# A change to a kernel

A Trainium2 kernel in Tile. Each change is traced through the code before it is run; then its result is given, and at the end why.

## The inputs

From the reference program:

~~~python
D_MODEL = 1024
BATCH = 1
SEQ = 512
DEPTH = 1
CHUNK = 64
QBLK = 128
N_MIXERS = 4
N_MEM = 256
ATT_HEADS = 16
ATT_HD = D_MODEL // ATT_HEADS
ML_HEADS = 4
ML_DK = D_MODEL // 2 // ML_HEADS
ML_DV = D_MODEL // ML_HEADS
GLA_HEADS = 4
GLA_DK = D_MODEL // 2 // GLA_HEADS
GLA_DV = D_MODEL // GLA_HEADS
GLA_RANK = 16
GLA_TAU = 16.0
XA_HEADS = 4
XA_HD = D_MODEL // XA_HEADS
D_FF = 2816
CONV_W = 3
DN_ALPHA = (2.0 * DEPTH) ** 0.25
DN_BETA = (8.0 * DEPTH) ** -0.25
LN_EPS = 1e-5
RMS_EPS = 1e-6
FOX_F_BIAS = 2.0
ML_F_BIAS = 3.0
SB_IN = 3 * D_MODEL
FOX_IN = 3 * D_MODEL + ATT_HEADS
ML_WIDTHS = [ML_HEADS * ML_DK, ML_HEADS * ML_DK, ML_HEADS * ML_DV, ML_HEADS * ML_DV, ML_HEADS, ML_HEADS]
GLA_WIDTHS = [GLA_HEADS * GLA_DK, GLA_HEADS * GLA_DK, GLA_HEADS * GLA_DV, GLA_HEADS * GLA_DV, GLA_RANK]
F32 = jnp.float32
DEPTH_2 = 2
N_A = DEPTH_2 // 2
N_B = DEPTH_2 - N_A
EPS = 1e-6
D_FF_2 = ((8 * D_MODEL + 3 * 256 - 1) // (3 * 256)) * 256
SSM_EXPAND = 2
CONV_W_2 = 4
def setup_inputs(seed=0):
    out = dict(first_inputs(seed))
    for name, value in second_inputs(seed + 1).items():
        if name != "x":
            out[name + "_2"] = value
    return out
def setup_inputs(seed=0):
    import zlib
    import numpy as np
    out = dict(_drawn_inputs(seed))
    spreads = {}
    factors = {'ffn_conv_b': 3.667, 'cmp_pos_k_2': 7.18}
    for name, (base, spread) in spreads.items():
        noise = np.random.default_rng([zlib.crc32(name.encode()), seed]).standard_normal(out[name].shape)
        drawn = base * np.exp(spread * noise) if base else spread * noise
        out[name] = __import__('jax').numpy.asarray(drawn.astype(out[name].dtype))
    for name, factor in factors.items():
        out[name] = (out[name] * factor).astype(out[name].dtype)
    return out
~~~

## The kernel

This version passes the check below. Parts that the changes do not touch are left out, as marked.

~~~python
import math
from contextlib import ExitStack
import numpy as np
import concourse.bass as bass
import concourse.tile as tile
from concourse import mybir
from concourse.masks import make_identity
from concourse._compat import with_exitstack
F32 = mybir.dt.float32
FR = mybir.dt.float32r
BF = mybir.dt.bfloat16
AF = mybir.ActivationFunctionType
ALU = mybir.AluOpType
AX = mybir.AxisListType
P = 128
T = 512
D = 1024
NT = 4
NK = 8
ALPHA = 2.0 ** 0.25
LN_EPS = 1e-5
RMS_EPS = 1e-6
NEG = -1e30
STAG = 5
LEAD = 3.0
MLEAD = 6.0
NL = 4
NRAW, NWH = 4, 6
FFN_GROUPS = (6, 8, 8)
NFF = 22
MOD_ORDER = (0, 1, 2, 3, 4, 5, 12, 13, 6, 7, 8, 9, 10, 11)
COLS = {}
def _col_layout():
    at = 0
    for name, n in (("ln_g", 24), ("ln_b", 24), ("ffn_conv", 132), ("ffn_conv_b", 44),
                    ("npre_mix", 16), ("npre_ffn", 16), ("npost_mix", 16), ("npost_ffn", 16),
                    ("kv_norm", 8), ("mod_b", 96), ("kv_mod_b", 16),
                    ("ssm_conv", 96), ("ssm_conv_b", 24), ("ssm_norm", 16), ("ssm_d", 16)):
        COLS[name] = (at, n)
        at += n
    return at
NCOLS = _col_layout()
class Stream:
    def __init__(self, nc, pool, plan, raw_bufs, hl_bufs, ahead):
        self.nc, self.pool, self.plan = nc, pool, plan
        self.rb, self.hb, self.ahead = raw_bufs, hl_bufs, ahead
        self.at = 0
        self.n_dma = 0
        self.n_split = 0
        self.raw = {}
        self.hl = {}
        self.hook = None
        self.kept = {}
        self.apart = {}
    def _dma(self, i):
        name, ap, w = self.plan[i]
        t = self.pool.tile([P, 1024], F32, name=f"raw{i}", tag="raw", bufs=NRAW)
        self.nc.sync.dma_start(t[:, :w], ap)
        self.raw[i] = t
    def _split(self, i):
        w = self.plan[i][2]
        t = self.raw.pop(i)
        if i in self.apart:
            h, l = [[self.apart[i]() for _ in range(2)] for _ in range(2)]
            for k in range(2):
                sl = slice(k * 512, (k + 1) * 512)
                self.nc.scalar.copy(h[k], t[:, sl])
                self.nc.vector.tensor_sub(l[k], t[:, sl], h[k].bitcast(F32))
            self.hl[i] = (h, l)
            return
        h, l = self.hl[i] = self._pair(i)
        self.nc.scalar.copy(h[:, :w], t[:, :w])
        self.nc.vector.tensor_sub(l[:, :w], t[:, :w], h[:, :w].bitcast(F32))
    def _pair(self, i):
        if i in self.kept:
            return self.kept[i](), self.kept[i]()
        h = self.pool.tile([P, 1024], FR, name=f"wh{i}", tag="wh", bufs=self.hb)
        l = self.pool.tile([P, 1024], FR, name=f"wl{i}", tag="wl", bufs=self.hb)
        return h, l
    def split_part(self, i, k):
        if k == 0:
            self.hl[i] = self._pair(i)
        h, l = self.hl[i]
        sl = slice(k * 512, (k + 1) * 512)
        self.nc.scalar.copy(h[:, sl], self.raw[i][:, sl])
        self.nc.vector.tensor_sub(l[:, sl], self.raw[i][:, sl], h[:, sl].bitcast(F32))
    def fill(self, upto):
        upto = min(upto, len(self.plan) - 1)
        while self.n_split <= upto:
            while self.n_dma <= self.n_split:
                self._dma(self.n_dma)
                self.n_dma += 1
            self._split(self.n_split)
            self.n_split += 1
    def group(self, names, aheads):
        at = self.at
        return [self.take(n, a, at) for n, a in zip(names, aheads)]
    def take(self, name, ahead=None, oldest=None):
        i = self.at
        assert self.plan[i][0] == name, (self.plan[i][0], name)
        upto = i + (self.ahead if ahead is None else ahead)
        self.fill(upto + sum(i < k <= upto for k in self.kept))
        self.at += 1
        oldest = i if oldest is None else oldest
        while self.n_dma < min(self.n_split + self.rb, len(self.plan)):
            self._dma(self.n_dma)
            self.n_dma += 1
        if self.hook and i == oldest:
            self.hook(i)
        return self.hl.pop(i)
def run_gens(*gens):
    live = [[g, float(next(g)), 0.0] for g in gens]
# ... lines 113 to 132 left out
def kernel_body(ctx: ExitStack, tc: tile.TileContext, ins, out, dbg=None):
# ... lines 134 to 139 left out
    bp = ctx.enter_context(tc.tile_pool(name="bp", bufs=1))
    sp = ctx.enter_context(tc.tile_pool(name="sp", bufs=4))
    pp = ctx.enter_context(tc.tile_pool(name="pp", bufs=8, space=bass.MemoryType.PSUM))
    ctx.enter_context(tc.manual_schedule())
    NG, NS = 17, 16
    uid = [0]
    def nm(s):
        uid[0] += 1
        return f"{s}_{uid[0]}"
    def gt(shape=(P, 1024), dt=F32, name="g"):
        return bp.tile(list(shape), dt, name=nm(name), tag="g", bufs=NG)
    def st(shape=(P, 512), dt=F32, name="s"):
        return bp.tile(list(shape), dt, name=nm(name), tag="s", bufs=NS)
    def bank(name="b"):
        return pp.tile([P, 512], F32, name=nm(name), tag="b", bufs=8)
    def small(w, name, bufs=3):
        return sp.tile([P, w], F32, name=nm(name), tag=name, bufs=bufs)
    def xt_pair():
        h = bp.tile([P, NK, T], FR, name=nm("xTh"), tag="xTh", bufs=1)
        l = bp.tile([P, NK, T], FR, name=nm("xTl"), tag="xTl", bufs=1)
        return h, l
    def f(ap):
        return ap.bitcast(F32)
    ident = cp.tile([P, P], F32, name="ident")
    make_identity(nc, ident)
    identb = cp.tile([P, P], BF, name="identb")
    V.tensor_copy(identb, ident)
    sbmask = cp.tile([P, P], BF, name="sbmask")
    G.memset(sbmask, 0.0)
    G.affine_select(out=sbmask, in_=sbmask, compare_op=ALU.is_gt, fill=NEG, base=0,
                    pattern=[[-1, P]], channel_multiplier=1)
    mhalf = cp.tile([P, 1], F32, name="mhalf")
    G.memset(mhalf, -0.5)
    onesr = cp.tile([P, P], FR, name="onesr")
    onesf = onesr.bitcast(F32)
    one = st((P, P), name="one")
    G.memset(one, 1.0)
    V.tensor_copy(onesr, one)
    dtb = cp.tile([32, 2], F32, name="dtb")
    nc.scalar.dma_start(dtb, ins["dtp"])
    sel = cp.tile([64, 32], F32, name="sel")
    nc.scalar.dma_start(sel, ins["sel"])
    cmaskb = cp.tile([P, P], BF, name="cmaskb")
    G.memset(cmaskb, 0.0)
    G.affine_select(out=cmaskb, in_=cmaskb, compare_op=ALU.is_ge, fill=NEG, base=0,
                    pattern=[[1, P]], channel_multiplier=-1)
    cols = cp.tile([P, NCOLS], F32, name="cols")
    nc.scalar.dma_start(cols, ins["cols"])
    def col(name, i, n=1):
        at = COLS[name][0] + i
        return cols[:, at:at + n]
    plan = []
    def add(name, key, w=1024):
        ap = ins[key]
        return [(name, ap[i], w) for i in range(ap.shape[0])]
    w_sbv = add("sbv", "w_sbv")
    w_sbqk = add("sbqk", "w_sbqk")
    plan += w_sbv
    for j in range(8):
        plan += [w_sbqk[j], w_sbqk[8 + j]]
    w_mem = add("mem", "memT")
    w_mk = add("mk", "w_mk")
    kept = [len(plan) + 2, len(plan) + 3]
    plan += w_mk[:2] + w_mem + w_mk[2:] + add("mixo", "w_mixo")
    plan += add("xaq", "w_xaq")
    kept += [len(plan), len(plan) + 1]
    plan += w_mem + add("mv", "w_mv") + add("xao", "w_xao")
    def plan_ffn(up, down, tag):
        u, d = add(tag + "u", up), add(tag + "d", down)
        j0 = 0
        for n in FFN_GROUPS:
            for j in range(j0, j0 + n):
                plan.extend([u[j], u[NFF + j]])
            for h in range(2):
                plan.extend(d[h * 11 + j0 // 2: h * 11 + (j0 + n) // 2])
            j0 += n
    plan_ffn("w_f1u", "w_f1d", "f1")
    w_ssm = {k: add("ssm" + k, "w_ssm" + k, 256 if k == "dt" else 1024) for k in ("dt", "z", "x", "B", "C")}
    plan += [w_ssm["B"][0], w_ssm["dt"][0], w_ssm["C"][0]] + w_ssm["x"][:4]
    for g in range(4):
        plan += w_ssm["z"][4 * g:4 * g + 4]
        if g < 3:
            plan += [w_ssm["B"][g + 1], w_ssm["C"][g + 1]] + w_ssm["x"][4 * g + 4:4 * g + 8]
    plan += add("ssmo", "w_ssmo")
    plan_ffn("w_f2u", "w_f2d", "f2")
    nsaq = add("nsaq", "w_nsaq")
    plan += add("wkv", "w_kv") + add("cmp", "w_cmp") + nsaq[:4] + add("nsag", "w_nsag", 384) + nsaq[4:]
    plan += add("nsao", "w_nsao")
    plan_ffn("w_f3u", "w_f3d", "f3")
    ws = Stream(nc, wp, plan, NRAW, NWH, 2)
    ws.kept = {i: lambda: gt(dt=FR, name="mem") for i in kept}
    def mm3(o, lh, ll, rh, rl, start, stop):
        mm(o, lh, rl, start=start, stop=False)
        mm(o, lh, rh, start=False, stop=False)
        mm(o, ll, rh, start=False, stop=stop)
    def split(psrc, h, l, scale=None):
        if scale is None:
            S.copy(h, psrc)
            V.tensor_sub(l, psrc, f(h))
        else:
            S.mul(h, psrc, scale)
            V.scalar_tensor_tensor(l, psrc, scale, f(h), ALU.mult, ALU.subtract)
    def ws_unit(b, u, x, c0, c1):
        h, l = u
        for k in range(NK):
            sl = slice(k * P, (k + 1) * P)
            mm3(b[:, c0:c1], h[:, sl], l[:, sl], x[0][:, k, c0:c1], x[1][:, k, c0:c1],
                k == 0, k == NK - 1)
    def staggered(names, unit, evac, rest):
        us = ws.group(names, [0] * len(names))
        bs = [bank() for _ in us]
        rest = list(rest)
        for q in range(len(us) + 1):
            while rest and rest[0][0] <= q:
                rest.pop(0)[1]()
                if not rest:
                    ws.fill(ws.at + 1)
            if q < len(us):
                unit[q](us[q], bs[q], (0, 256))
        for q, (u, b) in enumerate(zip(us, bs)):
            unit[q](u, b, (256, 512))
            evac(q, b)
            yield 5.2 if q else 10.4
    def ws_stage(name, n, x, evac, stag=0, tail=None):
        yield n * 5.2
        if stag:
            yield from staggered([name] * stag, [lambda u, b, c: ws_unit(b, u, x, *c)] * stag, evac, tail)
        for q in range(stag, n):
            u = ws.take(name)
            b = bank()
            ws_unit(b, u, x, 0, 512)
            evac(q, b)
            yield 5.2
    def drive(gen):
        for _ in gen:
            pass
    def ts_mm(b, u, kk, kt, t, start, stop):
        h, l = u
        sl = slice(t * P, (t + 1) * P)
        h, l = [p[kk] if isinstance(p, list) else p[:, kk * 512:(kk + 1) * 512] for p in (h, l)]
        mm3(b, kt[0][:, sl], kt[1][:, sl], h, l, start, stop)
    def run_stages(stages, t):
        for lag, what in stages:
            if 0 <= t - lag < NT:
                what(t - lag)
    def tails(stages, *places):
        return [(q, lambda t=NT + i: run_stages(stages, t)) for i, q in enumerate(places)]
    def down(name, kts, half0, half1, stages=(), last=True, final=False, nl=NL, apart=0):
        n = len(kts) // 2
        yield n * 10.4
        nl = min(nl, 2 * n) if last else 0
        units = [(hf, u) for hf in range(2) for u in range(n)]
        bs = [None, None]
        def one(hf, u, w, t):
            for kk in range(2):
                ts_mm(bs[hf][t], w, kk, kts[2 * u + kk], t, u == 0 and kk == 0, u == n - 1 and kk == 1)
        for hf, u in units[:2 * n - nl]:
            if u == 0:
                bs[hf] = [bank() for _ in range(NT)]
            while kts[2 * u] is None or kts[2 * u + 1] is None:
                yield None
            w = ws.take(name)
            for t in range(NT):
                one(hf, u, w, t)
                if u == 0 and hf:
                    half0(t, bs[0][t])
                if t % 2:
                    yield 2.6
        rest = units[2 * n - nl:]
        while any(k is None for k in kts):
            yield None
        if nl:
            for i in range(apart):
                ws.apart[ws.at + nl - 1 - i] = lambda: st(dt=FR, name="wx")
            wl = ws.group([name] * nl, [0] * (nl - 1) + [NWH - nl + apart])
            for hf in range(2):
                bs[hf] = bs[hf] or [bank() for _ in range(NT)]
        early = 0
        for t in range(NT):
            for (hf, u), w in zip(rest, wl if nl else ()):
# ... lines 320 to 333 stand in the diff
            if nl:
                yield 1.3 * nl
    def to_xT(src, t, x, ga, gb):
        sl = slice(t * P, (t + 1) * P)
        x32 = gt((P, NK, P), name="x32")
        bs = [bank() for _ in range(2)]
        for k in range(NK):
            nc.tensor.transpose(bs[k // 4][:, k % 4 * P:(k % 4 + 1) * P], src[:, k * P:(k + 1) * P], ident)
        for i in range(4):
            S.activation(x32[:, i, :], bs[0][:, i * P:(i + 1) * P], AF.Identity, bias=gb(i), scale=ga(i))
        for i in range(4):
            V.tensor_scalar(x32[:, 4 + i, :], bs[1][:, i * P:(i + 1) * P], ga(4 + i), gb(4 + i), ALU.mult, ALU.add)
        for q in range(2):
            ks = slice(4 * q, 4 * q + 4)
            S.copy(x[0][:, ks, sl], x32[:, ks, :])
            V.tensor_sub(x[1][:, ks, sl], x32[:, ks, :], f(x[0][:, ks, sl]))
    def rstd(var, eps, name="rs"):
        ve = small(1, "ve")
        V.tensor_scalar(ve, var, eps, None, ALU.add)
        r = small(1, name)
        G.tensor_tensor(r, ve, mhalf, ALU.pow)
        return r
    def rstd_sum(ss):
        ve = small(1, "ve")
        V.tensor_scalar(ve, ss, 1.0 / D, RMS_EPS, ALU.mult, ALU.add)
        r = small(1, "rs")
        G.tensor_tensor(r, ve, mhalf, ALU.pow)
        return r
    h = [None] * NT
    hsp = tc.dram_tile([T, D], F32, name="hsp")
    modc = cp.tile([P, 112], F32, name="modc")
    modp = [None]
    crow = cp.tile([P, D], F32, name="crow")
    class Mods:
        def __init__(self):
            self.order = [(8 * i + j, k) for i in MOD_ORDER for j in range(8) for k in range(2)]
            self.at, self.loaded, self.limit = 0, 0, 0
            self.raw = []
        def start(self):
            src = ins["c"]
            nc.scalar.dma_start(crow, bass.AP(tensor=src.tensor, offset=src.offset, ap=[[0, P], [1, D]]))
        def _load(self, upto):
            while self.loaded < min(upto, len(self.order)):
                r = st(name="mraw")
                nc.scalar.dma_start(r, ins["w_mod"][self.order[self.loaded]])
                self.raw.append(r)
                self.loaded += 1
        def step(self, n=1):
            for _ in range(n):
                self._step()
        def _step(self):
            if self.at == self.limit:
                return
            if self.at == 0:
                for k in range(2):
                    sl = slice(k * 512, (k + 1) * 512)
                    e = st(name="msig")
                    S.activation(e, crow[:, sl], AF.Sigmoid)
                    V.tensor_mul(crow[:, sl], crow[:, sl], e)
            i, k = self.order[self.at]
            self._load(min(self.at + 3, self.limit))
            r = self.raw.pop(0)
            self.at += 1
            if self.at % 16 == 1:
                modp[0] = sp.tile([P, 8, 2], F32, name=nm("modp"), tag="modp", bufs=2)
            V.scalar_tensor_tensor(r, r, 1.0, crow[:, k * 512:(k + 1) * 512], ALU.mult, ALU.mult,
                                   accum_out=modp[0][:, i % 8, k:k + 1])
            self._load(min(self.at + 3, self.limit))
            if self.at % 16 == 0:
                i -= 7
                bias = col("mod_b", i, 8) if i < 96 else col("kv_mod_b", i - 96, 8)
                m = modc[:, i:i + 8]
                V.tensor_add(m, modp[0][:, :, 0], modp[0][:, :, 1])
                V.tensor_add(m, m, bias)
        def until(self, idx):
            self.limit = (MOD_ORDER.index(idx) + 1) * 16
        def finish(self):
            while self.at < self.limit:
                self._step()
    mods = Mods()
# ... lines 414 to 435 left out
        for hf in range(2):
# ... lines 437 to 442 left out
        t = gt(name="row")
        src = ins[key]
        nc.scalar.dma_start(t, bass.AP(tensor=src.tensor, offset=src.offset + i * D, ap=[[0, P], [1, D]]))
        return t
    stats = {}
    def ln_half(t, b, hf):
        sl = slice(hf * 512, (hf + 1) * 512)
        V.scalar_tensor_tensor(h[t][:, sl], h[t][:, sl], ALPHA, b, ALU.mult, ALU.add)
        if hf == 0:
            stats[t] = small(12, "bst", bufs=5)
        V.bn_stats(stats[t][:, hf * 6:(hf + 1) * 6], h[t][:, sl])
    def ln_stat(t):
        mv = small(2, "mv")
        V.bn_aggr(mv, stats.pop(t))
        stats[t] = mv, rstd(mv[:, 1:2], LN_EPS)
    def ln_norm(t, cut=512):
        mv, r = stats.pop(t)
        xh = gt(name="xh")
        nmr = small(1, "nmr")
        V.scalar_tensor_tensor(nmr, mv[:, 0:1], -1.0, r, ALU.mult, ALU.mult)
        S.activation(xh[:, :cut], h[t][:, :cut], AF.Identity, bias=nmr, scale=r)
        if cut < D:
            V.tensor_scalar(xh[:, cut:], h[t][:, cut:], mv[:, 0:1], r, ALU.subtract, ALU.mult)
        return xh
    x = xt_pair()
    for q in range(4):
        r = wp.tile([P, 1024], F32, name=f"xraw{q}", tag="raw", bufs=NRAW)
        nc.sync.dma_start(r, ins["xT"][:, 2 * q:2 * q + 2, :].rearrange("p k t -> p (k t)"))
        if q == 0:
            ws._dma(0)
            ws.n_dma = 1
        r3 = r.rearrange("p (k t) -> p k t", k=2)
        if q:
            S.copy(x[0][:, 2 * q:2 * q + 2, :], r3)
            V.tensor_sub(x[1][:, 2 * q:2 * q + 2, :], r3, f(x[0][:, 2 * q:2 * q + 2, :]))
            continue
        for k in range(2):
            S.copy(x[0][:, k, :], r3[:, k, :])
            V.tensor_sub(x[1][:, k, :], r3[:, k, :], f(x[0][:, k, :]))
            ws.split_part(0, k)
        ws.n_split = 1
    vs = [gt(name="v") for _ in range(NT)]
    def v_proj():
        yield 8 * 5.2
        for hf in range(2):
            bs = [bank() for _ in range(NT)]
            for u in range(4):
                w = ws.take("sbv")
                for kk in range(2):
                    for t in range(NT):
                        k = 2 * u + kk
                        ts_mm(bs[t], w, kk, (x[0][:, k, :], x[1][:, k, :]), t, k == 0, k == NK - 1)
                yield 5.2
            for t in range(NT):
                S.copy(vs[t][:, hf * 512:(hf + 1) * 512], bs[t])
    drive(v_proj())
    att = [None] * 8
    qk = {}
    sk = {}
    SB_GRP = ((0, 1), (2,), (3,))
    def sb_dense(j):
        yield 10.4
        for which in range(2):
            w = ws.take("sbqk", min(2, 17 - 2 * j - which))
            b = bank()
            for k in range(NK):
                sl = slice(k * P, (k + 1) * P)
                mm3(b, w[0][:, sl], w[1][:, sl], x[0][:, k, :], x[1][:, k, :], k == 0, k == NK - 1)
                if k % 2:
                    yield 1.3
            o = gt((P, 2, T), FR, name="qk")
            split(b, o[:, 0, :], o[:, 1, :])
            lo, hi = slice(0, 64), slice(64, 128)
            if which == 0:
                q = qk[j, 0] = gt((P, 2, T), FR, name="qs")
                for hh, to, r, part in ((0, lo, lo, 0), (0, hi, lo, 1), (1, lo, hi, 1), (1, hi, hi, 0)):
                    nc.sync.dma_start(f(q[to, hh, :]), f(o[r, part, :]))
            else:
                k2 = qk[j, 1] = [gt((P, 2, T), FR, name="ks") for _ in range(2)]
                for hh, r in enumerate((lo, hi)):
# ... lines 523 to 530 stand in the diff
            for gi, grp in enumerate(SB_GRP):
                b = bank()
                at = 0
                for i in grp:
                    w = (i + 1) * P
                    tl = slice(i * P, (i + 1) * P)
                    o = b[:, at:at + w]
                    mm(o, q[:, hh, tl], k[:, 1, :w], start=True, stop=False)
                    mm(o, q[:, hh, tl], k[:, 0, :w], start=False, stop=False)
                    mm(b[:, at + w - P:at + w], identb, sbmask, start=False, stop=True)
                    at += w
                sg, kp = st(name="sg"), st(name="kp")
                S.activation(kp[:, :at], b[:, :at], AF.Sigmoid, scale=-0.125)
                S.activation(sg[:, :at], b[:, :at], AF.Sigmoid, scale=0.125)
                a0 = 0
                for i in grp:
                    w = (i + 1) * P
                    kr = rev(kp, a0, a0 + w)
                    V.tensor_tensor_scan(kr, kr, kr, 1.0, ALU.mult, ALU.bypass)
                    a0 += w
                a0 = 0
                for i in grp:
                    w = (i + 1) * P
                    V.tensor_mul(sg[:, a0:a0 + w - 1], sg[:, a0:a0 + w - 1], kp[:, a0 + 1:a0 + w])
                    sk[j, hh, i] = sg[:, a0:a0 + w]
                    a0 += w
                yield 0.7
    def sb_b(j):
        yield 2 * 3.5
        ob = bank()
        for hh in range(2):
            wt = {}
            for grp in ((0,), (1,), (2, 3)):
                b = bank()
                at = 0
                for s in grp:
                    for i in range(s, NT):
                        nc.tensor.transpose(b[:, at + (i - s) * P:at + (i - s + 1) * P],
                                            sk[j, hh, i][:, s * P:(s + 1) * P], ident)
                    at += (NT - s) * P
                o = st(name="wT")
                S.copy(o[:, :at], b[:, :at])
                at = 0
                for s in grp:
                    wt[s] = o[:, at:at + (NT - s) * P]
                    at += (NT - s) * P
            yield 1.1
            c = (2 * j + hh) * 64
            for s in range(NT):
                mm(ob[hh * 64:hh * 64 + 64, s * P:], vs[s][:, c:c + 64], wt[s],
                   start=s == 0, stop=s == NT - 1)
                yield 0.6
        for i in range(NT):
            sk.pop((j, 0, i)), sk.pop((j, 1, i))
        o = gt((P, 2, T), FR, name="att")
        split(ob, o[:, 0, :], o[:, 1, :])
        att[j] = (o[:, 0, :], o[:, 1, :])
    memT = []
    kT = [None] * 8
    vm = [None] * 2
    def mem_take():
        memT[:] = [tuple(m.rearrange("p (k t) -> p k t", k=4) for m in u) for u in ws.group(["mem"] * 2, [0, 1])]
    def mem_k():
        yield 8 * 2.6 + MLEAD
        first = ws.group(["mk"] * 2, [0, 0])
        mem_take()
        yield MLEAD
        for i in range(8):
            w = first.pop(0) if first else ws.take("mk")
            b = bank()
            for k in range(NK):
                sl = slice(k * P, (k + 1) * P)
                m = memT[k // 4]
                mm3(b[:, :256], w[0][:, sl], w[1][:, sl], m[0][:, k % 4, :], m[1][:, k % 4, :],
                    k == 0, k == NK - 1)
            o = st((P, 2, 256), FR, name="kT")
            split(b[:, :256], o[:, 0, :], o[:, 1, :])
            kT[i] = o
            yield 2.6
    def mem_v():
# ... lines 611 to 614 left out
        for hf in range(2):
            bs = [bank() for _ in range(2)]
            for u in range(4):
                w = ws.take("mv")
                for m in range(2):
                    for kk in range(2):
                        k = 2 * u + kk
                        mt = memT[k // 4]
                        ml = slice(m * P, (m + 1) * P)
                        mm3(bs[m], mt[0][:, k % 4, ml], mt[1][:, k % 4, ml],
                            w[0][:, kk * 512:(kk + 1) * 512], w[1][:, kk * 512:(kk + 1) * 512],
# ... lines 626 to 628 left out
            for m in range(2):
                split(bs[m], vm[m][0][:, sl], vm[m][1][:, sl])
# ... lines 631 to 634 left out
    def ln_stage(name, kts, idx):
        rows, state = [], {"x": None}
        def half1(t, b):
# ... lines 638 to 643 left out
        def after(t):
            if state["x"] is None:
                state["x"] = xt_pair()
            to_xT(xh[t], t, state["x"], lambda k: col("ln_g", idx * 8 + k), lambda k: col("ln_b", idx * 8 + k))
# ... lines 648 to 653 left out
        stages = [(1, after), (0, norm)]
        return down(name, kts, lambda t, b: ln_half(t, b, 0), half1, stages), state, tails(stages, 2)
# ... lines 656 to 777 left out
    def ffn(tag, act, tail, amid=()):
        amid = list(amid)
        j0 = 0
        for gi, n in enumerate(FFN_GROUPS):
            held = {}
            kk = []
            def evac(i, b, j0=j0, kk=kk, held=held, gi=gi):
                j = j0 + i // 2
                o = act(j, i % 2, b, held)
                if o is not None:
                    kk.append(o)
# ... lines 789 to 791 left out
            yield gi, kk
# ... lines 793 to 807 left out
    for gi, kk in ffn("f1", act1, tail):
        while behind:
            behind.pop(0)()
        if gi < 2:
# ... lines 812 to 817 left out
            drive(down("f1d", kk, lambda t, b: part(t, b, 0), lambda t, b: part(t, b, 1), last=False))
    last_k = kk
# ... lines 820 to 855 left out
    state = {"x": None}
# ... lines 857 to 863 left out
    def after2(t):
        if state["x"] is None:
            state["x"] = xt_pair()
        to_xT(xh.pop(t), t, state["x"], aA, aB)
# ... lines 868 to 871 left out
    stages = [(1, rms_b), (2, after2), (1, norm2c), (0, norm2)]
    drive(down("f1d", last_k, lambda t, b: half2(t, b, 0), half2b, stages, nl=6, apart=1))
    tail = tails(stages, 1, 4)
    x = state["x"]
# ... lines 876 to 941 left out
    def in_evac(kind, i, b):
        if kind == "dt":
            dts["b"] = b
        elif kind == "B":
            Bn[i] = st(name="Bn")
            conv4(b, 16 + i, Bn[i])
        elif kind == "C":
            Cn[i] = st(name="Cn")
            conv4(b, 20 + i, Cn[i])
        elif kind == "z":
# ... lines 952 to 1088 left out
            next(dtg)
    drive(staggered(["ssm" + k for k, _ in first],
                    [lambda u, b, c, m=32 if k == "dt" else P: in_unit(u, b, *c, m) for k, _ in first],
                    first_evac, tail))
    for i in range(1, 4):
        drive(in_dense([("x", i)]))
        if i < 3:
            next(dtg)
    kts = [None] * 16
    def keep(i):
        y = yst[i // 2][:, i % 2, :]
        if 2 <= i < 10:
            hi, lo = xy[0][:, i - 2, :], xy[1][:, i - 2, :]
        else:
            o = gt((P, 2, T), FR, name="yT")
            hi, lo = o[:, 0, :], o[:, 1, :]
        S.copy(hi, y)
        V.tensor_sub(lo, y, f(hi))
        kts[i] = (hi, lo)
        if i % 2:
            yst.pop(i // 2)
    def dense_units(g):
        z = [("z", 4 * g + j) for j in range(4)]
        if g < 3:
            return z + [("B", g + 1), ("C", g + 1)] + [("x", 4 * g + 4 + j) for j in range(4)]
        return z
    Gr = [Group(g) for g in range(4)]
    def scan_steps(g):
        q = Gr[g]
        return [
            [q.P] + ([lambda: next(dtg)] if g == 0 else []),
            [lambda: q.X(0), lambda: q.X(1)],
            [lambda: q.X(2), lambda: q.St(0), lambda: q.A(0)],
            [lambda: q.X(3), lambda: q.St(1)],
            [lambda: q.A(1), lambda: q.St(2)],
            [lambda: q.Y(0), lambda: q.A(2)],
            [lambda: q.Y(1), lambda: q.A(3)],
            [lambda: q.Y(2)],
            [lambda: q.Y(3)],
            [],
        ]
    def post_stage(name, kts, gp, ypart, ab, final=None, done=None):
        yg, s0, r1 = {}, {}, {}
        state = {"x": None}
        def half(t, b, hf):
            sl = slice(hf * 512, (hf + 1) * 512)
            if ypart is None:
                y, src = st(name="yg"), b
            else:
                y = src = ypart[t, hf]
                V.tensor_add(y, y, b)
            ss = small(1, "ss0", bufs=10)
            j = st(name="junk")
            S.activation(j, src, AF.Square, accum_out=ss)
            V.tensor_mul(y, src, gp[:, sl])
            yg[t, hf], s0[t, hf] = y, ss
        def half1(t, b):
            half(t, b, 1)
            ss = small(1, "ss")
            V.tensor_tensor(ss, s0.pop((t, 0)), s0.pop((t, 1)), ALU.add)
            r1[t] = rstd_sum(ss)
        def add(t):
            r = r1.pop(t)
            for hf in range(2):
                sl = slice(hf * 512, (hf + 1) * 512)
                V.scalar_tensor_tensor(h[t][:, sl], yg.pop((t, hf)), r, h[t][:, sl], ALU.mult, ALU.add)
            if final is None:
                rms_a(t)
            else:
                final(t)
        def scale(t):
            rms_c(t)
            if done is not None:
                done(t)
        def turn(t):
            if callable(ab):
                ab(t, xh.pop(t))
                return
            if state["x"] is None:
                state["x"] = xt_pair()
            to_xT(xh.pop(t), t, state["x"], *ab)
        stages = [(0, add)] if final else [(1, rms_b), (2, turn), (1, scale), (0, add)]
        return (down(name, kts, lambda t, b: half(t, b, 0), half1, stages, final=bool(final),
                     **(dict(nl=5, apart=1) if name=="nsao" else {})), state,
                tails(stages, 1, 4))
    gpg, gps = gate_row(2, ("npost_mix", 0)), []
    for g in range(4):
        steps = scan_steps(g)
        if g:
            q = Gr[g - 1]
            steps[1] = [q.F] + steps[1]
            steps[2] = [q.N0] + steps[2]
            steps[3] = [q.N] + steps[3]
        if g == 3:
            steps[0] += [lambda: next(gpg)]
            steps[1] += [lambda: next(gpg)]
            steps[2] += [lambda: gps.append(next(gpg))]
        for n, (u, todo) in enumerate(zip(dense_units(g), steps)):
            if g == 3 and n == 3:
                keep(0)
                keep(1)
            drive(in_dense([u]))
            for go in todo:
                go()
    xy = xt_pair()
    for i in range(2, 4):
        keep(i)
    gen, pst, tail = post_stage("ssmo", kts, gps[0], None, ada(4, 3, "npre_ffn", 0))
    next(gen)
    q = Gr[3]
    rest = dict(zip((0, 1, 3, 4, 6, 8, 10), [*steps[4:9], [q.F, q.N0], [q.N]]))
    for u in range(12):
        if u % 2 == 0 and u < 8:
            keep(u + 4)
            keep(u + 5)
        next(gen)
        for go in rest.get(u, ()):
            go()
    mods.until(11)
    ws.hook = lambda i: mods.step(2)
    for i in range(12, 16):
        keep(i)
    for t in range(NT):
        h[t] = gt(name="h")
        G.dma_start(h[t], hsp[t * P:(t + 1) * P, :])
    drive(gen)
    x = pst["x"]
    kts = None
    if "xm0" in dbg:
        for _, go in tail:
            go()
        for t in range(NT):
            nc.sync.dma_start(dbg["xm0"][t * P:(t + 1) * P, :], h[t])
        return
    def act2(j, which, b, held):
        if which == 0:
            c = st(name="sa")
            S.activation(c, b, AF.Silu)
            held[0] = c
            return None
        c = held.pop(0)
        V.tensor_mul(c, c, b)
        o = gt((P, 2, T), FR, name="pT")
        split(c, o[:, 0, :], o[:, 1, :])
        return (o[:, 0, :], o[:, 1, :])
    def ffn2(tag, gate, npost, tail, ab, final=None, done=None):
        yp, rows = {}, gate_row(gate, npost)
        gps = []
        for gi, kk in ffn(tag, act2, tail, [lambda: gps.append(next(rows))] * 3):
            if gi == 2:
                break
            def part(t, b, hf, gi=gi):
                if gi == 0:
                    yp[t, hf] = st(name="yp")
                    S.copy(yp[t, hf], b)
                else:
                    V.tensor_add(yp[t, hf], yp[t, hf], b)
            drive(down(tag + "d", kk, lambda t, b: part(t, b, 0), lambda t, b: part(t, b, 1), last=False))
        gen, pst, rest = post_stage(tag + "d", kk, gps[0], yp, ab, final, done)
        drive(gen)
        return pst["x"], rest
    xr = [None] * NT
    def to_raw(src, t):
        xr[t] = gt((P, NK, P), name="xr")
        for q in range(2):
            b = bank()
            for i in range(4):
# ... lines 1256 to 1269 left out
    state = {"x": None}
    def kv_after(t, src):
        if state["x"] is None:
            state["x"] = xt_pair()
            state["ab"] = ada(13, 12, "kv_norm", 0)
        to_raw(src, t)
        tmp = gt((P, NK, P), name="x32")
        affine(t, state["x"], tmp, *state["ab"])
# ... lines 1278 to 1282 left out
    x = state["x"]
# ... lines 1284 to 1305 left out
    def kv_evac(cg, t, b):
# ... lines 1307 to 1311 left out
        if br == 0:
            kk_[t] = st((P, 2, 4, 64), name="kk")
# ... lines 1314 to 1321 left out
    for tp in range(2):
        bs = [bank() for _ in range(2)]
        for u in range(4):
            if tp == 0:
                wl.append(ws.take("wkv", (3, 2, 1, 1)[u], at0))
            for i in range(2):
                for kk in range(2):
                    k = 2 * u + kk
                    ts_mm(bs[i], wl[u], kk, (x[0][:, k, :], x[1][:, k, :]), 2 * tp + i, k == 0, k == NK - 1)
            if tp == 0 and u % 2 == 0:
                tail[u // 2][1]()
        for i in range(2):
            kv_evac(0, 2 * tp + i, bs[i])
# ... lines 1335 to 1339 left out
    def kv_rest():
        yield 8 * 5.2
        for cg in (1, 2):
            bs = [bank() for _ in range(NT)]
            for u in range(4):
                w = ws.take("wkv")
                for t in range(NT):
                    for kk in range(2):
                        k = 2 * u + kk
                        ts_mm(bs[t], w, kk, (x[0][:, k, :], x[1][:, k, :]), t, k == 0, k == NK - 1)
                    if t % 2:
                        yield 2.6
            for t in range(NT):
                kv_evac(cg, t, bs[t])
# ... lines 1354 to 1423 left out
        for hf in range(2):
# ... lines 1425 to 1474 left out
    def queries(hf, between):
# ... lines 1476 to 1485 left out
        for t in range(NT):
            b = bank()
            for u in range(4):
                for kk in range(2):
                    k = 2 * u + kk
                    ts_mm(b, w[u], kk, (x[0][:, k, :], x[1][:, k, :]), t, k == 0, k == NK - 1)
# ... lines 1492 to 1541 left out
    kts = [None] * 8
# ... lines 1543 to 1655 left out
    def at_o(it):
        pr, hh, br = it
        if hh and br:
# ... lines 1659 to 1664 left out
            kts[pr] = (k[:, 0, :], k[:, 1, :])
# ... lines 1666 to 1702 left out
    late = {-1: [lambda: cmp_exp(1, 1)], 0: [lambda: cmp_soft_b(1, 0)], 1: [lambda: cmp_soft_b(1, 1)]}
    gen, gp8, nsao = None, gate_row(8, ("npost_mix", 1)), []
    def nsao_start():
        nsao.extend(post_stage("nsao", kts, gp, None, ada(10, 9, "npre_ffn", 1)))
        next(nsao[0])
    tbank = [bank("tp") for _ in T_GRP]
    for n in range(-1, len(items)):
# ... lines 1710 to 1727 left out
        if n > 28:
            next(nsao[0])
        at(0, at_v)
        if n > 28:
            next(nsao[0])
# ... lines 1733 to 1740 left out
        for go in late.get(n, []):
# ... lines 1742 to 1757 left out
    gen, pst, tail = nsao
    drive(gen)
    x = pst["x"]
    kts = None
# ... lines 1762 to 1769 left out
    ffn2("f3", 11, ("npost_ffn", 1), tail, None, final=store)
# ... lines 1771 to 1778 left out
def layout(i):
# ... lines 1780 to 1798 left out
    a["w_ssmo"] = _ts(i["ssm_w_out_2"][0])
# ... lines 1800 to 1807 left out
    order = [(2 * gp + r) * 4 + j for gp in range(2) for j in range(4) for r in range(2)]
    wq = i["nsa_w_q_2"][0]
    a["w_nsaq"] = _ts(wq[:, :D].reshape(D, 16, 64)[:, order].reshape(D, D))
    wg = wq[:, D:].reshape(D, 16, 3)[:, order].reshape(NK, P, 48)
    a["w_nsag"] = wg.transpose(1, 0, 2).reshape(1, P, NK * 48)
    a["w_nsao"] = _ts(i["nsa_w_o_2"][0].reshape(16, 64, D)[order].reshape(D, D))
# ... lines 1814 to 1852 left out
~~~

## The check

Each version is built for the chip and then run in the instruction-level simulator with its race detector on. The run must end, and the outputs must be finite and agree with the reference within bounds. A version can fail by a data race, a semaphore race, a deadlock, NaN or inf, wrong values, a read of memory that it has not written, or a refusal by the build. The simulator fills memory that was never written with NaN and refuses most reads of bytes that still belong to an earlier tile. Tile gives a tile its slot at its first write; tiles of one tag take their slots in the order in which the code first writes them, while other ready work may be reordered; a deadlock over slots is found when the kernel is built. The race detector takes semaphore waits and drains, with what follows from them, as order. Queue order serves between TensorE's matmuls and transposes, except in the row-tile case below; on another engine it does not order a compute instruction's write after an earlier compute instruction's read, whatever the distance. It also counts as data races, when nothing orders them, two engines on one PSUM bank and 32-partition quadrant, reads included; two matmuls from different row tiles of one tiling mode into one bank and quadrant; and two Pool instructions in which different Q7 cores both read or both write the same 16 partitions, the cores being counted from each operand's start partition. A wait on an engine's compute instruction covers its earlier compute instructions. Most reads of SBUF or PSUM bytes last written under another tensor's name are refused, padding included.

## Change 1, to the kernel above

~~~diff
--- before.py
+++ after.py
@@ -320,14 +320,19 @@
                 one(hf, u, w, t)
                 if nl > n and (hf, u) == (0, n - 1):
                     half0(t, bs[0][t])
+                if last and (hf, u) == (1, 1) and t in (3,):
+                    run_stages([s for s in stages if s[0] > 1], t)
             if nl == n:
                 while early < (NT if final else t + 1):
                     half0(early, bs[0][early])
                     early += 1
             late = stages
-            if last and t == NT - 1:
+            if last and t in (3,):
+                late = [s for s in stages if s[0] < 2]
+            elif last and t == NT - 1:
                 late = [s for s in stages if s[0] < 2]
                 run_stages([s for s in stages if s[0] > 1], t)
+            if last and t == NT - 1:
                 ws.fill(ws.at + 2)
             half1(t, bs[1][t])
             run_stages(late, t)
@@ -523,8 +528,8 @@
                     for to in (lo, hi):
                         nc.sync.dma_start(f(k2[hh][to]), f(o[r]))
     def sb_a(j):
-        yield 2 * 2.2 + (LEAD if j else 2 * LEAD)
-        yield LEAD if j else 2 * LEAD
+        yield 2 * 2.2 + LEAD
+        yield LEAD
         q, ks = qk.pop((j, 0)), qk.pop((j, 1))
         for hh in range(2):
             k = ks[hh]
~~~

### Trace

1. The diff, hunk by hunk.
- Hunk 1, in `down`: the lag-2 call `run_stages([s for s in stages if s[0] > 1], t)` for t = 3 moves from after the `rest` loop into it, under `(hf, u) == (1, 1)`. A new branch `t in (3,)` sets `late` only. `ws.fill(ws.at + 2)` gets its own `if`. This touches the lag-2 stages (`after2`, `turn`), the tags "b", "g", "xTh", "xTl", and `state["x"]`.
- Hunk 2, in `sb_a`: two yielded numbers lose the doubling of `LEAD` at j = 0. This touches the interleaving in `run_gens` and the pops of `qk`.

2. Branches. NT - 1 = 3, so `t in (3,)` is true whenever the `elif` would be, and the `elif` is dead. The lag-2 stage for t = 3 therefore runs only if (1, 1) is in `rest`. `ws.fill` still runs at t = 3, before `half1`.

3. What does t = 3 cover? `run_stages` calls `what(t - lag)`, so lag 2 at t = 3 is tile 1. Tile 0 runs at t = 2 through `late = stages`. Tiles 2 and 3 come from `tails(stages, 1, 4)` at t = 4 and 5. Nothing else calls `turn(1)` or `after2(1)`.

4. Is (1, 1) in `rest = units[2 * n - nl:]` for each caller?
- `ln_stage`: lags 1 and 0, so there is no lag-2 stage.
- Last "f1d": 8 kts, n = 4, nl = 6. rest = (0,2),(0,3),(1,0)..(1,3), so it is present.
- "nsao": n = 4, nl = 5. rest = (0,3),(1,0)..(1,3), so it is present.
- Last "f2d": n = 4, nl = 4. rest = (1,0)..(1,3), so it is present.
- Last "f3d": `final=store`, stages are `[(0, add)]` only.
- `last=False` calls have no stages.
- "ssmo": `kts = [None] * 16`, n = 8, nl = NL = 4. rest = units[12:] = (1,4),(1,5),(1,6),(1,7), so (1, 1) is absent.

5. Following "ssmo". It has `final=None`, so stages include `(2, turn)`, and `ab = ada(4, 3, "npre_ffn", 0)` gives the `to_xT` path.
- t = 2: `turn(0)` makes `xt_pair()` and writes columns 0:128.
- t = 3: `late` drops lag 2 and the moved call never fires, so `turn(1)` is lost.
- Tails: `turn(2)` and `turn(3)` write columns 256:512.
- Result: `x[0][:, ks, 128:256]` and `x[1][:, ks, 128:256]` are never written under the new names.

6. First reader. `x = pst["x"]` precedes the "f2" FFN. The call of the up stage lies in left-out lines 789 to 791. The printed `staggered` starts with `unit[q](us[q], bs[q], (0, 256))`, and `ws_unit` reads `x[0][:, k, c0:c1]`, which includes 128:256. The non-staggered form reads 0:512. Both tags have `bufs=1`, so those bytes were last written as `xy`: `keep(i)` writes `xy[0][:, i - 2, :]` for i = 2..9, all k and all columns. The matmul reads bytes written under an earlier tile's name, and the check refuses that read.

7. Could the build stop first over the skipped stage? `xh[1]` (made in `rms_a`, left out) is written and never popped. It has one reader fewer, so its "g" slot can only be released earlier. No Python lookup needs `turn(1)`, since `state["x"]` is already set at t = 2. Two "b" banks and one `x32` are not requested, which lowers slot pressure.

8. Does the earlier position deadlock where (1, 1) is present? Take "f2d" at t = 3.
- `bs[0][0..3]` were read by `half0`. With nl == n and `final` false, `early` runs to t + 1, so `half0(3)` comes after the loop.
- At the moved call the live banks are `bs[0][3]` and `bs[1][3]`. `to_xT` takes two more, four of eight.
- For "f1d" and "nsao", `half0(3)` already ran at (0, 3), leaving `bs[1][3]` live.
- The transposes land in other banks between `mm3` groups of `bs[1][3]`, and the Trainium skill's PSUM page limits the clearing of written-bits to the bank of the output.
- `xh[1]` comes from the lag-1 `scale` at t = 2, which is before the call. The x pair exists since t = 2.
- The move itself is sound on these lines.

9. Hunk 2. For j = 0 `sb_a` resumes earlier relative to `sb_dense`. It runs `qk.pop((j, 0)), qk.pop((j, 1))`, which needs both entries made. The body of `run_gens` and its call are left out. For j ≥ 1 the values are unchanged. The data order from the `nc.sync` DMAs into `q` and `k2` to the matmuls follows tile dependencies once the keys exist. The printed lines show no fault here, though a missing key at j = 0 cannot be tested.

10. Weighing.
- The lost `turn(1)` in "ssmo" is certain on every schedule and leads to a read of xTh and xTl bytes belonging to `xy`.
- That refusal comes before any wrong value reaches an output.
- A build failure from hunk 2, or from a slot cycle after the reordering, is only possible and is not shown by printed lines.
- The version is forecast to fail at the first "f2u" matmul with a read of another tile's data.

Verdict before the run: it reads memory that it has not written, or goes out of bounds (chance of passing: 4 in 100).

### Result

The version read memory that it had not written, or went out of bounds.

~~~text
RuntimeError: Attempt to read data for sbuf tensor xTl_1265_10163 (id: 1401) accessed memory that's potentially conflicting with
  - xTl_1152_9382 (line 159, id: 1268)
~~~

## Trying a fix

Step 5 found this fault and step 6 its reader: xTl_1265_10163 is the tile read, and xTl_1152_9382 (line 159, id 1268) is most likely `xy`'s low half. The repair must give "ssmo" its lag-2 call, so the `t in (3,)` branch, which makes no call itself, may drop it from `late` only where `rest` holds (1, 1).

~~~diff
--- before.py
+++ after.py
@@ -328,5 +328,5 @@
                     early += 1
             late = stages
-            if last and t in (3,):
+            if last and t in (3,) and (1, 1) in rest:
                 late = [s for s in stages if s[0] < 2]
             elif last and t == NT - 1:
~~~

For "ssmo" the `elif` becomes live, so `turn(1)` runs after the loop as in the passing kernel and writes columns 128:256. The other callers with a lag-2 stage keep the earlier position, still once. The failing version was already built, which speaks against a slot deadlock or a missing `qk` key. The two banks and the `x32` that return were there before the change. The remaining risk is a race in "f2d" or "nsao", which the stopped run likely never reached. Chance of passing: 91 in 100.

The patched version passed the check.

By the code "ssmo" gets its lag-2 call back, and the run shows that the version passes the check; the patched version was not run on a chip. This is a cure: `turn(1)` again writes columns 128:256 of the new pair. For "ssmo" the call keeps its old place after the loop. The last "f1d", "nsao" and "f2d" keep the earlier one. No run tested the `sb_a` hunk alone.

## Why change 1 failed

The rule comes from the code: a call placed under `(hf, u) == (1, 1)` fires only if `units[2 * n - nl:]` holds (1, 1), and the `elif` that kept the old call is shadowed, since NT - 1 = 3. Before the change the call stood under `if last and t == NT - 1:`, outside the loop over units, so every caller with a lag-2 stage reached it. By the code, a chip would multiply stale `xy` values for tokens 128 to 255 and give wrong results (not run).

The trace in hindsight. The forecast was right. Step 4 decided it, and steps 5 and 6 followed the lost call to the stale read. Step 8 has two slips that did not touch the verdict. At the moved call for "f2d", `half0` has read only `bs[0][0]` to `bs[0][2]`, as the step's own next line implies, since `half0(3)` comes after the loop. There `turn` likely calls `kv_after` and `to_raw` first; the "f2" call of `ffn2` is left out, and `to_raw` also takes two banks. Step 6 rested on the left-out up-stage call of `ffn`, steps 7 and 8 on the left-out `rms_a` and `rms_c`, and step 9 on the left-out body of `run_gens`. The failing version reached the simulator, so `qk.pop` at j = 0 found its keys and the build met no slot cycle. The patched version passed with the earlier position kept for the callers whose `rest` holds (1, 1), which bears out step 8's verdict on the move itself. The message names xTl, which fits `rl` as the first of the two `x` operands read in `mm3`.

To carry over. When a call is moved under a condition on loop indices in a helper with several callers, list the index set each caller actually produces (here from n and nl) and confirm that in each caller that needs the call either the condition is met or a live fallback makes the call. Check also whether a fallback `elif` is shadowed by the branch above it.
